# A change to a kernel

A Trainium2 kernel in raw Bass. Each change is traced through the code before it is run; then its result is given, and at the end why.

## The inputs

From the reference program:

~~~python
D_MODEL = 1024
BATCH = 1
SEQ = 512
DEPTH = 2
DEC_BATCH = 1
DEC_SEQ = 32
PAST_LEN = 256
CHUNK = 64
D_MIX = D_MODEL
D_POOL = D_MIX // 4
POOL_WINDOWS = (2, 4, 8, 16)
POOL_GROUP = D_POOL // len(POOL_WINDOWS)
POOL_HIST = max(POOL_WINDOWS) - 1
D_CONF = (D_MIX - D_POOL) // 2
CONF_WIDTH = 31
D_SC = D_MIX - D_POOL - D_CONF
SC_WIDTH = 3
D_IN = D_POOL + 2 * D_CONF + 3 * D_SC
PEER_HEADS = 8
PEER_NKEYS = 128
PEER_EXPERTS = PEER_NKEYS * PEER_NKEYS
PEER_TOPK = 16
PEER_DKEY = 128
PEER_DHALF = PEER_DKEY // 2
PEER_BLOCK = 128
EPS = 1e-6
kernel_name = 'hybrid_pool_conformer_shortconv_peer_step'
_drawn_inputs = setup_inputs
def setup_inputs(seed: int = 0) -> dict:
    key = jax.random.key(seed)
    ks = jax.random.split(key, 24)
    def nrm(k, shape, scale):
        return jax.random.normal(k, shape, jnp.float32) * scale
    return {
        'x_prompt': nrm(ks[0], (BATCH, SEQ, D_MODEL), 1.0),
        'x_sample': nrm(ks[1], (DEC_BATCH, DEC_SEQ, D_MODEL), 1.0),
        'state_pool': nrm(ks[2], (DEPTH, DEC_BATCH, POOL_HIST, D_POOL), 1.0),
        'state_dwconv': nrm(ks[3], (DEPTH, DEC_BATCH, CONF_WIDTH - 1, D_CONF), 0.5),
        'state_shortconv': nrm(ks[4], (DEPTH, DEC_BATCH, SC_WIDTH - 1, D_SC), 1.0),
        'g_mix': 1.0 + nrm(ks[5], (DEPTH, D_MODEL), 0.02),
        'w_in': nrm(ks[6], (DEPTH, D_MODEL, D_IN), D_MODEL ** -0.5),
        'w_pool': nrm(ks[7], (DEPTH, len(POOL_WINDOWS), POOL_GROUP, POOL_GROUP), POOL_GROUP ** -0.5),
        'pool_scale': 1.0 + nrm(ks[8], (DEPTH, D_POOL), 0.02),
        'w_dw': nrm(ks[9], (DEPTH, CONF_WIDTH, D_CONF), CONF_WIDTH ** -0.5),
        'b_dw': nrm(ks[10], (DEPTH, D_CONF), 0.02),
        'ln_g': 1.0 + nrm(ks[11], (DEPTH, D_CONF), 0.02),
        'ln_b': nrm(ks[12], (DEPTH, D_CONF), 0.02),
        'w_sc': nrm(ks[13], (DEPTH, SC_WIDTH, D_SC), SC_WIDTH ** -0.5),
        'w_out': nrm(ks[14], (DEPTH, D_MIX, D_MODEL), D_MIX ** -0.5),
        'g_ffn': 1.0 + nrm(ks[15], (DEPTH, D_MODEL), 0.02),
        'w_q': nrm(ks[16], (DEPTH, D_MODEL, PEER_HEADS * PEER_DKEY), D_MODEL ** -0.5),
        'sub_keys': nrm(ks[17], (DEPTH, PEER_HEADS, 2, PEER_NKEYS, PEER_DHALF), PEER_DHALF ** -0.5),
        'expert_u': nrm(ks[18], (DEPTH, PEER_EXPERTS, D_MODEL), D_MODEL ** -0.5),
        'expert_v': nrm(ks[19], (DEPTH, PEER_EXPERTS, D_MODEL), PEER_HEADS ** -0.5),
        'g_final': 1.0 + nrm(ks[20], (D_MODEL,), 0.02),
    }
def setup_inputs(seed=0):
    import zlib
    import numpy as np
    out = dict(_drawn_inputs(seed))
    spreads = {}
    factors = {'ln_b': 2.804, 'g_final': 2.953}
    for name, (base, spread) in spreads.items():
        noise = np.random.default_rng([zlib.crc32(name.encode()), seed]).standard_normal(out[name].shape)
        drawn = base * np.exp(spread * noise) if base else spread * noise
        out[name] = __import__('jax').numpy.asarray(drawn.astype(out[name].dtype))
    for name, factor in factors.items():
        out[name] = (out[name] * factor).astype(out[name].dtype)
    return out
~~~

## The kernel

This version passes the check below. Parts that the changes do not touch are left out, as marked.

~~~python
import math
from contextlib import ExitStack
import concourse.bass as bass
from concourse import mybir
ALU = mybir.AluOpType
ACT = mybir.ActivationFunctionType
AX = mybir.AxisListType
F32 = mybir.dt.float32
U32 = mybir.dt.uint32
I32 = mybir.dt.int32
P = 128
RING = 13
GROUP = 8
TICKS = 42
EPS = 1e-6
LOWEST = -3.0e38
NORM, NORM_ROWS, TURN_X, HT_SET, PROJ_A, PROJ_B, GATE_SIGMOID, HISTORY, GLU = 0, 1, 2, 3, 4, 6, 6, 6, 7
CONV, PROJ_C, KEEP_B, POOLING, TURN_B, POOL_MIX, SH_COPY, POOL_KEEP, SHORT, MEAN, CENTRE = 8, 8, 9, 9, 10, 10, 11, 11, 12, 12, 13
OUT_A, OUT_B, SQUARE, VAR, SCALE, SILU, REPEAT, OUT_C, STATES, X1 = 13, 14, 14, 15, 16, 17, 18, 18, 19, 19
# ... lines 20 to 25 stand in the diff
U_QUARTERS = ([8] * 4 + [16] * 2 + [6, 6, 1, 1, 1, 1, 8, 8] + [2] * 8 + [3, 3, 4, 3, 3],
              [4] * 8 + [2, 2, 2, 2, 8, 8, 4, 4] + [4, 6, 6, 8, 8] + [5, 5, 5, 6, 6, 5])
V_CLOSE = [2, 3, 3, 4, 4, 4] + [4] * 6 + [2] * 3
V_QUARTERS = ([0] * 5 + [32, 0, 2, 5, 5, 5, 5, 1, 1, 0, 2, 2, 1, 1, 1, 1, 2, 2, 2, 3, 3, 2] + V_CLOSE,
              [0] * 9 + [6, 6, 6, 2, 2, 2, 2, 0, 2, 1, 2, 1, 2, 2, 2, 3, 3, 2] + V_CLOSE)
# ... lines 31 to 37 stand in the diff
V_CONV = [1] * 8 + [6] * 4 + [0] * 13 + V_LATE
V_SHORT = [0.5] * 8 + [6] * 4 + [0] * 13 + V_LATE
V_LIGHT = [1] * 8 + [4] * 4 + [0.5] * 13 + V_LATE
V_OWN = {0: V_QUARTERS[0], 1: V_QUARTERS[1], 2: V_CONV, 3: V_LIGHT, 4: V_ALONE, 5: V_SHORT, 6: V_LIGHT, 7: V_ALONE, 8: V_SHORT}
U_END = [27, 27, 26, 26, 8, 26, 26, 8, 26, 26]
GELU, WEIGH, TURN = 0, 1, 2
V_PLAN = {0: [(0, 42, 0, 0, 128)], 1: [(0, 42, 1, 0, 96)],
          2: [(0, 25, 1, 96, 128), (29, 42, 2, 0, 56)],
          3: [(0, 25, 2, 56, 84), (25, 35, 2, 84, 128)], 4: [(0, 36, 3, 0, 128), (37, 42, 4, 0, 14)],
          5: [(1, 14, 4, 14, 32), (29, 42, 5, 0, 56)],
          6: [(0, 25, 5, 56, 84), (25, 35, 5, 84, 128)], 7: [(0, 36, 6, 0, 128), (37, 42, 7, 0, 14)],
          8: [(1, 14, 7, 14, 32), (29, 42, 8, 0, 56)], 9: [(0, 25, 8, 56, 128), (29, 42, 9, 0, 48)],
# ... lines 50 to 57 left out
def build(nc, A, O):
    DEPTH, D = A["g_mix"].shape
    SEQ, LS = A["x_prompt"].shape[1], A["x_sample"].shape[1]
    DP, DC, DSC = A["state_pool"].shape[3], A["state_dwconv"].shape[3], A["state_shortconv"].shape[3]
    HP, HC, HS = A["state_pool"].shape[2], A["state_dwconv"].shape[2], A["state_shortconv"].shape[2]
    NE = A["expert_u"].shape[1]
    HEADS, NK, DH = A["sub_keys"].shape[1], A["sub_keys"].shape[3], A["sub_keys"].shape[4]
    TOPK = 16
    KPICK = HEADS * TOPK
    DC8 = D // P
    CP, CC, CS = DP // P, DC // P, DSC // P
# ... lines 69 to 75 left out
    assert (CP, CC, CS, DC8, KPICK, NK, DH, COPIES, SPICK) == (2, 3, 3, 8, 128, 128, 64, 4, 32)
    assert sorted(ORDER) == [(l, k) for l in range(DEPTH) for k in range(TILES)]
    def layer(m):
        return ORDER[m][0]
# ... lines 80 to 83 left out
    def width(m):
        return LS if is_sample(m) else P
# ... lines 86 to 97 left out
    def upto(m, part=QUARTERS - 1):
        return QUARTERS + m if m else part + 1
    def weighed(m, part=QUARTERS - 1):
# ... lines 101 to 109 left out
    def above(m):
        return ORDER.index((layer(m) - 1, ORDER[m][1]))
# ... lines 112 to 118 left out
    def u_at(n, tick):
        if 0 <= n < QUARTERED:
            return [("u", n, r) for r in range(sum(U_QUARTERS[n][:tick]), sum(U_QUARTERS[n][:tick + 1]))]
        return [("u", n, r) for r in share(U_LONG if U_END[n] > 8 else U_WEIGHT, 0, U_END[n], 0, picks(n), tick)] if 0 <= n < ITEMS else []
# ... lines 123 to 125 left out
    def merged(some, others):
        both = [((i + 0.5) / len(part), p, key) for p, part in enumerate((some, others)) for i, key in enumerate(part)]
        return [key for _, _, key in sorted(both)]
    def opening():
        first, second = ([key for tick in ticks for key in u_at(0, tick)] for ticks in (range(4), range(4, 6)))
        some = [key for tick in range(6) for key in v_at(0, tick)]
        return first[:-PARKED - 1] + merged(first[-PARKED - 1:], some[:PARKED]) + merged(second, some[PARKED:])
    FETCHES = opening() + [key for n in range(ITEMS + 1) for tick in range(0 if n else 6, TICKS)
                           for key in v_at(n, tick) + u_at(n, tick)]
    AT = {key: i for i, key in enumerate(FETCHES)}
    assert len(AT) == sum(picks(v) + width(v) for v in range(ITEMS))
# ... lines 137 to 142 left out
    def last_v(v):
        return "v", v, width(v) - 1
# ... lines 145 to 149 left out
    def per_band(v):
        return width(v) // 4
    def bands(v):
        return 4 if is_sample(v) else 1
    def spread(v):
        return P if is_sample(v) else width(v)
    GROUPS = [(v, g) for v in range(ITEMS) for g in range(width(v) // GROUP)]
    def groups_at(n, tick):
        after = v_at(n, tick + 1) if tick + 1 < TICKS else v_at(n + 1, 0)
# ... lines 159 to 162 left out
    def weighed_at(n, tick):
        return [p for p in range(QUARTERS) if n < QUARTERED and tick == GELU_AT[n][p]]
    def loads_at(n, tick):
        return [(i, v) for i, (_, v, at, _) in enumerate(X_PLAN) if at == (n, tick)]
    def sums_at(n, tick):
        return [(i, v) for i, (what, v, _, at) in enumerate(X_PLAN) if at == (n, tick) and what != "norm"]
    def norms_at(n, tick):
        return [(i, v) for i, (what, v, _, at) in enumerate(X_PLAN) if at == (n, tick) and what != "sum"]
# ... lines 171 to 176 left out
    def banded(v, turned):
        size = width(v) // bands(v)
# ... lines 179 to 194 left out
    with ExitStack() as ctx:
# ... lines 196 to 199 left out
        def sem(name):
            return ctx.enter_context(nc.semaphore(name))
# ... lines 202 to 211 left out
        work = sb("work", [P, 1440])
        zbuf = sb("zbuf", [P, CC, HC + P])
# ... lines 214 to 223 left out
        best = sb("best", [P, KPICK])
        ident = sb("ident", [P, P])
# ... lines 226 to 229 left out
        chan = sb("chan", [P, DEPTH, CC, HC + 1 + 3 + HS + 1])
# ... lines 231 to 238 left out
        NCH = HC + 1 + 3 + HS + 1
        TAP, BIAS, LNG, LNB, STAP = 0, HC + 1, HC + 2, HC + 3, HC + 4
        TAP_LOADS = ((0, 16), (16, 24), (24, 28), (28, HC + 1))
        FIRST_TAPS = HC + 1 - 8
        PARTS = ((0, 3), (3, 5), (5, 7), (7, 8))
        upper = work[:, 0:1024]
        zc = work[:, 0:384].rearrange("p (c t) -> p c t", c=CC)
        sig = work[:, 384:768].rearrange("p (c t) -> p c t", c=CC)
        lnstd = work[:, 384:512]
        win_a = work[:, 384:384 + CP * (HP + P)].rearrange("p (c t) -> p c t", c=CP)
        win_b = work[:, 672:672 + CP * (HP + P)].rearrange("p (c t) -> p c t", c=CP)
        pdif = work[:, 960:1216].rearrange("p (c t) -> p c t", c=CP)
        shc = yT[:, CP + CC:DC8, :]
        qT = work[:, 0:1024].rearrange("p (h t) -> p h t", t=P)
        prod = rows[:, 5:9, :].rearrange("p r d -> p (r d)")[:, 0:(HC + 1) * P].rearrange("p (k t) -> p k t", t=P)
        prod01 = rows[:, 9:11, :].rearrange("p r d -> p (r d)").rearrange("p (k c t) -> p k c t", c=2, t=P)
        qT0 = rows[:, RING - 1, :].rearrange("p (h t) -> p h t", t=P)
        cand = work[:, 0:512].rearrange("p (h a b) -> p h a b", h=2, a=TOPK)
        left = work[:, 512:1024]
        onehot = [work[:, o:o + 512].rearrange("p (h s m) -> p h s m", h=2, s=TOPK) for o in (0, 512)]
        tv = work[:, 1024:1088].rearrange("p (h q k) -> p h q k", h=2, q=2)
        ti = work[:, 1088:1152].bitcast(U32).rearrange("p (h q k) -> p h q k", h=2, q=2)
        tif = work[:, 1152:1216].rearrange("p (h q k) -> p h q k", h=2, q=2)
        bj = work[:, 1216:1248].bitcast(U32).rearrange("p (h k) -> p h k", h=2)
        ab = work[:, 1248:1312].bitcast(U32).rearrange("p (q h k) -> p q h k", q=2, h=2)
        abf = work[:, 1312:1376].rearrange("p (q h k) -> p q h k", q=2, h=2)
        ij = work[:, 1376:1440].rearrange("p (q h k) -> p q h k", q=2, h=2)
# ... lines 266 to 275 left out
        p_conv = tri(psB[:, 0:384])
        p_mean, p_var = psB[:, 0:128], psB[:, 128:256]
        p_ya = tri(psB[:, 512:768])
        q0 = [tri(ps[:, o:o + 256]) for ps in (psB, psH) for o in (0, 512)]
        def scores0(pair, h, half, kept=False):
            o = 512 * half + 256 * (pair == 3) + NK * h
            return (psA, acc, x_out if kept else psB, x_out if kept else psB)[pair][:, o:o + NK]
        ids_turned = [psA[:, 0:LS], acc[:, 0:LS], psA[:, 0:LS], psA[:, 512:512 + LS]]
        between, last_place = psB[:, 768:768 + LS], psH[:, 0:LS]
        coef_turned = [[acc[:, 512:512 + LS], psA[:, 0:LS], between, last_place], [between] * 3 + [last_place]]
        p_u0 = tri(psH[:, 0:256])
        FIRST_STD = 14
        first_scale = stat[:, FIRST_STD + 1:FIRST_STD + 2]
# ... lines 289 to 294 stand in the diff
                       [(mbuf, c, HS) for c in range(CS)]
        s_const = sem("consts_made")
        s_ones = sem("vector_consts_made")
        s_prm = sem("taps_loaded")
        s_gn = sem("gains_loaded")
        s_gnT = sem("gains_turned")
        s_gnS = sem("gains_stored")
        s_u0 = sem("first_u_made")
        s_pAt = sem("u_val_gate_by_token_made")
        s_pAc = sem("u_val_gate_by_token_copied")
        s_p2 = sem("first_tap_products_made")
        s_pp = sem("first_tap_products_halved")
# ... lines 307 to 327 left out
        s_qry = sem("queries_made")
        s_sc2 = sem("last_scores_made")
        s_sck = sem("first_tile_last_scores_kept")
        s_hst = sem("states_loaded")
        s_hstT = sem("states_turned")
        s_hist = sem("histories_set")
        s_x = sem("x_loaded")
        s_std1 = sem("x_std")
        s_inv1 = sem("x_std_inverted")
        s_xn = sem("x_normed")
        s_t1 = sem("x_turned")
        s_hT = sem("hT_set")
# ... lines 340 to 345 stand in the diff
        s_var = sem("ln_sum_sq")
        s_lstd = sem("ln_std")
        s_xhat = sem("ln_normed")
        s_pd = sem("pool_diff")
        s_ya = sem("pool_mixed")
        s_sh = sem("s_h_copied")
        s_yp = sem("yT_pool_set")
        s_yb = sem("yT_conf_set")
        s_yc = sem("yT_short_set")
        s_yr = sem("yT_conf_repeated")
        s_nst = sem("new_states_turned")
        s_nsc = sem("new_states_copied")
# ... lines 358 to 395 left out
        def rows_of(m):
            k = ORDER[m][1]
            return slice(k * P, k * P + width(m))
        def x_source(m):
            if layer(m):
# ... lines 401 to 409 left out
        def _(sp):
            def load_params():
# ... lines 412 to 419 left out
                for name, r in (("b_dw", BIAS), ("ln_g", LNG), ("ln_b", LNB)):
# ... lines 421 to 440 left out
            def load_x(m):
# ... lines 442 to 446 left out
                if layer(m):
                    sp.wait_ge(s_xost, stored(above(m)))
                for q in range(loads(m)):
                    n = width(m)
                    sp.dma_start(xb[q * n:(q + 1) * n, :], x_source(m)).then_inc(s_x, 16)
            def load_states(m):
                l = layer(m)
                sp.wait_ge(s_idsT, upto(m - 1))
                sp.dma_start(upper[0:HP, 0:DP], A["state_pool"][l, 0]).then_inc(s_hst, 16)
                sp.dma_start(upper[0:HC, DP:DP + DC], A["state_dwconv"][l, 0]).then_inc(s_hst, 16)
                sp.dma_start(upper[0:HS, DP + DC:D], A["state_shortconv"][l, 0]).then_inc(s_hst, 16)
            def store_states(m):
                l, o = layer(m), "sample" if is_sample(m) else "prompt"
                sp.wait_ge(s_nsc, state_count(m))
                sp.dma_start(O["new_pool_" + o][l, 0], upper[0:HP, 0:DP]).then_inc(s_nso, 16)
                sp.dma_start(O["new_dwconv_" + o][l, 0], upper[0:HC, DP:DP + DC]).then_inc(s_nso, 16)
                sp.dma_start(O["new_shortconv_" + o][l, 0], upper[0:HS, DP + DC:D]).then_inc(s_nso, 16)
            def mixer(m, tick):
# ... lines 465 to 468 left out
                if tick == X1:
                    sp.wait_ge(s_x1, m + 1)
                    sp.dma_start(x_mid[rows_of(m), :], xb[0:width(m), :]).then_inc(s_xst, 16)
# ... lines 472 to 478 left out
            def edges(n, tick):
# ... lines 480 to 499 left out
                if n == SWITCH:
                    before = sum(layer(m) == 0 for m in range(ITEMS))
# ... lines 502 to 538 left out
        def _(pool):
# ... lines 540 to 548 left out
            def first_conv():
# ... lines 550 to 552 left out
                add_halves(prod[:, 16:HC + 1, :], HC + 1 - 16)
                nc.gpsimd.tensor_tensor(zc[:, CC - 1, :], prod[:, 0, :], prod[:, 16, :], ALU.add).then_inc(s_c2, 1)
                pool.wait_ge(s_p2, 3)
                add_halves(prod01, HC + 1 - FIRST_TAPS)
                pool.sem_inc(s_c1, 1)
            nc.gpsimd.memset(w_pool[:, :, :], 0.0).then_inc(s_wpz, 1)
            nc.gpsimd.memset(ident[:, :], 0.0).then_inc(s_const, 1)
            nc.gpsimd.iota(iota_i[:, :], pattern=[[1, TOPK]], base=0, channel_multiplier=0).then_inc(s_const, 1)
            pool.wait_ge(s_const, 2)
            nc.gpsimd.affine_select(out=ident[:, :], in_=ident[:, :], compare_op=ALU.not_equal, fill=1.0,
                                    base=0, pattern=[[-1, P]], channel_multiplier=1).then_inc(s_const, 1)
            first_conv()
            for at, (kind, m, i) in enumerate(FETCHES):
                j = at % RING
# ... lines 567 to 577 left out
                if at == RING - 1:
                    pool.wait_ge(s_sc2, 1)
                if at >= RING:
                    pool.wait_ge(s_free[j], at // RING)
# ... lines 582 to 585 left out
        def _(act):
# ... lines 587 to 592 left out
            def rms_std(src, junk, out, n, done):
                step(nc.scalar.activation(junk, src, ACT.Square, accum_out=stat[0:n, out:out + 1]))
                settle()
                nc.scalar.activation(stat[0:n, out + 1:out + 2], stat[0:n, out:out + 1], ACT.Sqrt,
                                     bias=eps[0:n, :], scale=1.0 / D).then_inc(done, 1)
            def norm_rows(m, col, inverted, done):
                act.wait_ge(inverted, m + 1)
                if m and col == 0:
                    act.wait_ge(s_h, m)
                nc.scalar.activation(xn, xb[:, :], ACT.Copy, scale=stat[:, col + 1:col + 2]).then_inc(done, 1)
            def keep_keys():
                act.wait_ge(s_ktT, 1)
                nc.scalar.copy(keys[:, :, :].rearrange("p h n -> p (h n)"), acc[:, :]).then_inc(s_kset, 1)
# ... lines 606 to 611 stand in the diff
                if tick == NORM:
                    act.wait_ge(s_x, x_loads(m))
                    if m:
                        act.wait_ge(s_idsT, upto(m - 1, 0))
                    rms_std(xb[:, :], psA[:, :], 0, P, s_std1)
                if tick == NORM_ROWS:
                    norm_rows(m, 0, s_inv1, s_xn)
                if tick == PROJ_A + 1 and m:
                    act.wait_ge(s_pAt, m)
                    if m == 1:
                        act.wait_ge(s_ids, routed(0, QUARTERS - 1))
                    nc.scalar.copy(upper, psB[:, :]).then_inc(s_pAc, 1)
# ... lines 624 to 629 stand in the diff
                if tick == (SH_COPY if m else KEEP_B):
                    if m:
                        act.wait_ge(s_pB, m)
                    else:
                        act.wait_ge(s_pC, 1)
                    nc.scalar.copy(shc[:, :, 0:L], p_sh[:, :, 0:L]).then_inc(s_sh, 1)
                if tick == POOL_KEEP:
                    act.wait_ge(s_ya, m + 1)
                    for c in range(CP):
                        step(nc.scalar.activation(yT[:, c, 0:L], p_ya[:, c, 0:L], ACT.Copy,
# ... lines 640 to 645 stand in the diff
                if tick == VAR:
                    act.wait_ge(s_var, m + 1)
                    nc.scalar.activation(lnstd[:, 0:L], p_var[:, 0:L], ACT.Sqrt, bias=eps[:, :],
                                         scale=1.0 / DC).then_inc(s_lstd, 1)
                if tick == SILU:
                    act.wait_ge(s_xhat, m + 1)
                    for c in range(CC):
                        step(nc.scalar.activation(yT[:, CP + c, 0:L], zc[:, c, 0:L], ACT.Silu,
                                                  bias=chan[:, l, c, LNB:LNB + 1], scale=chan[:, l, c, LNG:LNG + 1]))
                    settle()
                    act.sem_inc(s_yb, 1)
                if tick == STD2:
# ... lines 658 to 660 left out
                    else:
                        rms_std(xb[:, :], work[:, 0:D], FIRST_STD, P, s_std2)
# ... lines 663 to 667 left out
                if tick == SCORES:
# ... lines 669 to 672 left out
                    for q in range(2):
                        cols = slice(512 * q, 512 * q + 512)
                        nc.scalar.copy(xb[:, cols], psB[:, cols]).then_inc(s_qt, 1)
                    for q in range(2):
                        act.wait_ge(s_qtT, turned(m, q))
                        nc.scalar.copy(qT[:, 4 * q:4 * q + 4, :], tri(psA[:, 512 * q:512 * q + 512]))\
# ... lines 679 to 681 left out
            def exponents(m, part):
                act.wait_ge(s_e, upto(m, part))
                logit = best[:, columns(m, part, 1)]
                if m:
                    nc.scalar.activation(logit, logit, ACT.Exp).then_inc(s_exp, 1)
                else:
                    act.wait_ge(s_inv2, 1)
                    nc.scalar.activation(logit, logit, ACT.Exp, scale=first_scale).then_inc(s_exp, 1)
            def gelu_of(n, part=0):
# ... lines 691 to 694 left out
                else:
                    nc.scalar.activation(dots[:, cols], dots[:, cols], ACT.Gelu, scale=first_scale).then_inc(s_gelu, 1)
            def keep_coefficients(n):
                act.wait_ge(s_cturn, weighed(n))
                nc.scalar.copy(coefT[:, n % 2, 0:width(n)], psH[:, 0:width(n)]).then_inc(s_cT, 1)
            def keep_quarter(n, part):
                act.wait_ge(s_cturn, weighed(n, part))
                nc.scalar.copy(coefT[:, n, LS * part:LS * (part + 1)], coef_turned[n][part]).then_inc(s_cT, 1)
            def keep_scores():
                act.wait_ge(s_sc2, 1)
                act.wait_ge(s_k1st, 16)
                nc.scalar.copy(x_out[:, :], psB[:, :]).then_inc(s_sck, 1)
            def lay_out_quarter(v, g):
# ... lines 708 to 713 left out
                for q in range(COPIES):
# ... lines 715 to 717 left out
                    step(nc.scalar.copy(dst, src[:, 2 * g4:2 * g4 + 2, :]))
                settle()
                act.sem_inc(s_strip, 1)
            def lay_out(v, g):
# ... lines 722 to 726 left out
                if v == QUARTERED and g < 2:
                    for q in range(1, COPIES):
                        step(nc.scalar.copy(laid_off(q)[:, k % 2 * GROUP:(k % 2 + 1) * GROUP], strip[:, 0:GROUP]))
                    settle()
                dst, src = laid[:, k % 2 * GROUP:(k % 2 + 1) * GROUP], coefT[:, v % 2, 0:width(v)]
                dst = dst.rearrange("p (b a) -> p b a", a=4)
                src = src.rearrange("p (a b) -> p b a", a=4)[:, g * GROUP // 4:(g + 1) * GROUP // 4, :]
                nc.scalar.copy(dst, src).then_inc(s_strip, 1)
            def final_std(i, v):
# ... lines 736 to 740 left out
                rms_std(x_out[0:n, :], work[0:n, 0:D], final_column(v), n, s_fstd)
            def root_table():
                nc.scalar.activation(junk[:, :], eps[:, :], ACT.Sqrt)
            def first_products():
                act.wait_ge(s_z, 1)
                act.wait_ge(s_prmS, 1)
                step(nc.scalar.activation(prod[:, 0, :], zbuf[:, CC - 1, 0:P], ACT.Identity,
                                          bias=chan[:, 0, CC - 1, BIAS:BIAS + 1], scale=chan[:, 0, CC - 1, 0:1]))
                for k in range(1, HC + 1):
# ... lines 750 to 752 left out
                    step(nc.scalar.activation(prod[:, k, :], zbuf[:, CC - 1, k:k + P], ACT.Copy,
                                              scale=chan[:, 0, CC - 1, k:k + 1]))
                settle()
                act.sem_inc(s_p2, 1)
                for k in range(FIRST_TAPS, HC + 1):
                    for c in range(CC - 1):
                        step(nc.scalar.activation(prod01[:, k - FIRST_TAPS, c, :], zbuf[:, c, k:k + P], ACT.Copy,
                                                  scale=chan[:, 0, c, k:k + 1]))
                settle()
                act.sem_inc(s_p2, 1)
            def first_queries():
                for pair in range(HEADS // 2):
                    act.wait_ge(s_qry, pair + 1)
                    nc.scalar.copy(qT0[:, 2 * pair:2 * pair + 2, :], q0[pair])\
                        .then_inc(s_qT, 1)
            act.dma_start(xb[:, :], x_source(0)).then_inc(s_x, 16)
            for j, (k, e) in enumerate(PARTS):
# ... lines 770 to 780 left out
                    keep_keys()
                if tick == NORM2:
                    keep_second_keys()
            first_queries()
            keep_scores()
            exponents(0, 0)
            for n in range(ITEMS + 2):
                for tick in range(TICKS):
                    if (n, tick) == (0, 3):
                        exponents(0, 1)
                    if (n, tick) == (0, 5):
                        exponents(0, 2)
                        exponents(0, 3)
                    for part in weighed_at(n, tick):
                        gelu_of(n, part)
                        keep_quarter(n, part)
                    for v in ended(n, tick, GELU):
                        gelu_of(v)
                    for v in ended(n, tick, TURN):
                        keep_coefficients(v)
                    for i, v in norms_at(n, tick):
                        final_std(i, v)
                    if n + 1 < ITEMS:
                        mixer(n + 1, tick)
                    for v, g in groups_at(n, tick):
                        if v < QUARTERED:
                            lay_out_quarter(v, g)
                        else:
                            lay_out(v, g)
        @block.tensor
        def _(pe):
            def turn(out, in_, n=P):
                return nc.tensor.transpose(out, in_, ident[0:n, 0:n])
            def turn_tile(m, out, in_):
                if not is_sample(m):
                    return turn(out[:, 0:P], in_[:, :])
                for q in range(COPIES):
                    r = slice(q * LS, (q + 1) * LS)
                    last = nc.tensor.matmul(out[r, 0:LS], in_[r, 0:SPICK], ident[r, r], start=True, stop=True)
                return last
            def turn_quarter(out, in_, part):
                for q in range(COPIES):
                    last = nc.tensor.matmul(out[q * LS:(q + 1) * LS, :], in_[:, SPICK * part:SPICK * (part + 1)],
                                            ident[:, :].rearrange("p (j q) -> p q j", q=COPIES)[:, q, :],
# ... lines 825 to 841 left out
            def taps():
                pe.wait_ge(s_prm, 16 * (len(TAP_LOADS) + 4))
                for l in range(DEPTH):
                    for c in range(CC):
                        o = (l * CC + c) * 64
# ... lines 847 to 856 left out
            def project_out(m, c, start, stop):
                pe.wait_ge(s_wout, 16 * (layer(m) + 1))
# ... lines 859 to 865 left out
            def project(m, dst, first, k):
                pe.wait_ge(s_win[k // 2], 16 * (layer(m) + 1))
                for c in range(DC8):
                    o = first + c * P
                    last = nc.tensor.matmul(dst[:, c * P:c * P + width(m)], w_in[:, k, o:o + P], hT[:, k, 0:width(m)],
                                            start=k == 0 and c % 4 == 0, stop=k == DC8 - 1, skip_group_check=True)
                return last
            def mixer(m, tick):
                l = layer(m)
                L = width(m)
                if tick == NORM:
                    if is_sample(m):
                        pe.wait_ge(s_hst, 48 * samples(m))
                        for i, (_, _, n) in enumerate(STATE_CHUNKS):
# ... lines 880 to 892 left out
                if tick in (PROJ_A, PROJ_A + 1):
                    for k in range(4 * (tick - PROJ_A), 4 * (tick - PROJ_A) + 4):
                        pe.wait_ge(s_win[k // 2], 16 * (l + 1))
                        for half in (0, 512):
                            last = nc.tensor.matmul(psB[:, half:half + 512], hT[:, k, :], w_in[:, k, half:half + 512],
                                                    start=k == 0, stop=k == DC8 - 1, skip_group_check=True)
# ... lines 899 to 908 left out
                    pe.wait_ge(s_idsT, QUARTERS)
                    pe.wait_ge(s_cT, weighed(0, 1))
                if m and tick in (PROJ_B, PROJ_B + 1):
                    for k in range(4 * (tick - PROJ_B), 4 * (tick - PROJ_B) + 4):
                        for half in (0, 512):
                            nc.tensor.matmul(psA[:, half:half + 512], hT[:, k, :], w_in[:, k, D + half:D + half + 512],
                                             start=k == 0, stop=k == DC8 - 1, skip_group_check=True)
                        if k < DC8 - 1:
                            yield
                if tick == PROJ_C:
                    pe.wait_ge(s_z, m + 1)
                    for k in range(DC8):
# ... lines 921 to 926 stand in the diff
                        last = turn(psA[:, c * P:(c + 1) * P], hT[:, c, :])
                    last.then_inc(s_pB, 1)
                    yield
                if tick == POOL_MIX:
                    if m == 2:
                        pe.wait_ge(s_cT, weighed(1, 0))
                    pe.wait_ge(s_wp, 16 * (l + 1) * len(WINDOWS))
                    pe.wait_ge(s_pd, m + 1)
                    for c in range(CP):
                        last = nc.tensor.matmul(p_ya[:, c, 0:L], w_pool[:, c, :], pdif[:, c, 0:L],
                                                start=True, stop=True)
                    last.then_inc(s_ya, 1)
# ... lines 939 to 944 stand in the diff
                    last.then_inc(s_mean, 1)
                if tick == OUT_A:
                    pe.wait_ge(s_yc, m + 1)
                    project_out(m, 0, True, False)
                    yield
                    project_out(m, 1, False, False)
                if tick == OUT_B:
                    project_out(m, 5, False, False)
                    yield
                    project_out(m, 6, False, False)
                if tick == VAR:
                    pe.wait_ge(s_sq, m + 1)
                    for c in range(CC):
                        last = nc.tensor.matmul(p_var[:, 0:L], ones[:, :], sig[:, c, 0:L],
                                                start=c == 0, stop=c == CC - 1)
# ... lines 960 to 962 left out
                if tick == OUT_C:
                    if outputs_state(m):
                        pe.wait_ge(s_lstd, m + 1)
                        for i, (buf, c, n) in enumerate(STATE_CHUNKS):
                            last = turn(psB[0:n, i * P:(i + 1) * P], buf[:, c, L:L + n])
# ... lines 968 to 994 left out
                if tick in (QUERY, QUERY + 1):
# ... lines 996 to 998 left out
                    for k in range(4 * (tick - QUERY), 4 * (tick - QUERY) + 4):
                        for half in (0, 512):
                            last = nc.tensor.matmul(psB[:, half:half + 512], hT[:, k, :], w_q[:, k, half:half + 512],
                                                    start=k == 0, stop=k == DC8 - 1, skip_group_check=True)
# ... lines 1003 to 1006 left out
                if tick == SCORES:
# ... lines 1008 to 1017 left out
                    for q, dst, made in ((0, psB, s_sc), (1, psA, s_sc2)):
                        yield
                        pe.wait_ge(s_qT, copied(m, q))
                        for h in range(4 * q, 4 * q + 4):
                            for half in range(2):
                                r = slice(half * DH, (half + 1) * DH)
                                to, t, o = dst, slice(0, P), 512 * half + NK * (h % 4)
                                if is_sample(m):
                                    to, t, o = psB, slice(h // 2 * LS, (h // 2 + 1) * LS), 512 * half + NK * (h % 2)
                                last = nc.tensor.matmul(to[t, o:o + NK], qT[r, h, t], keys[r, h, :],
# ... lines 1028 to 1047 left out
            def add_tokens(some):
                for _, v, i in some:
                    at = AT["v", v, i]
# ... lines 1051 to 1059 left out
                    first = (k % 2 * GROUP + i % GROUP + 1) * LS - 1 - (QUARTERS * b if v < QUARTERED else b)
                    start, stop = i < 4, i + 4 >= width(v)
                    parts, n = max(2, sections(v)), sections(v)
                    for s in range(parts):
                        g, c, e = (a + 4 // n * s) % 4, D // parts * s, D // parts * (s + 1)
                        last = nc.tensor.matmul(acc[LS * g:LS * (g + 1), c:e], strip[:, first:first + LS],
                                                rows[:, at % RING, c:e], start=start, stop=stop,
                                                skip_group_check=True)
                    last.then_inc(s_free[at % RING], 1)
            def first_projection():
                pe.wait_ge(s_hT, 1)
                def gated(part):
                    pe.wait_ge(s_win[part], 16)
                    for k in range(*PARTS[part]):
                        for c in range(CP, DC8):
                            last = nc.tensor.matmul(psB[:, c * P:(c + 1) * P], w_in[:, k, c * P:(c + 1) * P], hT[:, k, :],
                                                    start=k == 0 and c in (CP, 4), stop=k == DC8 - 1,
                                                    skip_group_check=True)
                    return last
                def pooled(part):
                    for k in range(*PARTS[part]):
                        for c in range(CP):
                            last = nc.tensor.matmul(p_u0[:, c, :], w_in[:, k, c * P:(c + 1) * P], hT[:, k, :],
                                                    start=k == 0 and c == 0, stop=k == DC8 - 1, skip_group_check=True)
# ... lines 1084 to 1097 left out
            def first_queries():
                pe.wait_ge(s_hT2a, 1)
                pe.wait_ge(s_wq, 16)
                def queries(pair):
                    for k in range(DC8):
                        if k == 4 and pair == 0:
                            pe.wait_ge(s_hT2, 1)
                        for h in (2 * pair, 2 * pair + 1):
                            last = nc.tensor.matmul(q0[pair][:, h % 2, :], w_q[:, k, h * P:(h + 1) * P], hT[:, k, :],
                                                    start=k == 0 and h % 2 == 0, stop=k == DC8 - 1,
                                                    skip_group_check=True)
# ... lines 1109 to 1154 left out
            for n in range(ITEMS + 1):
                for tick in range(TICKS):
# ... lines 1157 to 1161 left out
                    if (n, tick) == (0, GELU_AT[0][0] + 1):
                        turn_quarter_coefficients(0, 0)
                    for part in weighed_at(n, tick):
                        if part and not (n, tick) == (0, GELU_AT[0][0]):
# ... lines 1166 to 1171 left out
                    some = 8 if (n, tick) == (0, 5) else 4
                    if n + 1 < ITEMS:
                        for _ in mixer(n + 1, tick):
                            if tokens:
                                add_tokens(tokens[:some])
                                tokens = tokens[some:]
                    for i in range(0, len(tokens), some):
                        add_tokens(tokens[i:i + some])
                    if (n, tick) == (1, GELU_AT[1][0]):
                        turn_quarter_coefficients(1, 0)
        @block.vector
        def _(dve):
# ... lines 1184 to 1193 left out
            def consts():
# ... lines 1195 to 1201 left out
                for g, w in enumerate(WINDOWS):
# ... lines 1203 to 1213 left out
                dve.wait_ge(s_gnS, 1)
            def channels():
                dve.wait_ge(s_prmT, 1)
                nc.vector.tensor_copy(
                    chan[:, :, :, :].rearrange("p l c r -> p (l c) r"),
                    acc[:, 0:DEPTH * CC * 64].rearrange("p (g r) -> p g r", r=64)[:, :, 0:NCH]).then_inc(s_prmS, 1)
                dve.wait_ge(s_prmS, 1)
            def invert_std(col, n=P):
                return nc.vector.reciprocal(stat[0:n, col + 1:col + 2], stat[0:n, col + 1:col + 2])
            def scale_turned(ps_src, l, first, c=0, e=DC8):
                return nc.vector.tensor_tensor(
                    hT[:, c:e, :], ps_src[:, c * P:e * P].rearrange("p (c t) -> p c t", t=P),
# ... lines 1226 to 1236 stand in the diff
                        if k == 0:
                            step(nc.vector.tensor_scalar(p_conv[:, c, 0:L], z, w, chan[:, l, c, BIAS:BIAS + 1],
                                                         ALU.mult, ALU.add))
                        else:
                            to = zc if k == HC else p_conv
                            step(nc.vector.scalar_tensor_tensor(out=to[:, c, 0:L], in0=z, scalar=w,
                                                                in1=p_conv[:, c, 0:L], op0=ALU.mult, op1=ALU.add))
            def histories(m):
                for buf, h in ((zbuf, HC), (ubuf, HP), (mbuf, HS)):
                    if first_tile(m):
                        chain(nc.vector.memset(buf[:, :, 0:h], 0.0))
# ... lines 1248 to 1250 left out
            def pool_windows(m):
                L = width(m)
                E = HP + L
# ... lines 1254 to 1260 left out
                for g, w in enumerate(WINDOWS):
                    r, c = slice(64 * (g % 2), 64 * (g % 2) + 64), g // 2
                    step(nc.vector.scalar_tensor_tensor(
                        out=pdif[r, c, 0:L], in0=sums[g][r, c, HP:E], scalar=1.0 / w,
# ... lines 1265 to 1275 left out
            def repeat(first, end):
                step(nc.vector.tensor_copy(
                    yT[:, first:end, LS:P].rearrange("p c (q t) -> p c q t", t=LS),
                    yT[:, first:end, 0:LS].unsqueeze(2).to_broadcast([P, end - first, COPIES - 1, LS])))
            def short_conv(m):
                l, L = layer(m), width(m)
# ... lines 1282 to 1284 left out
                step(nc.vector.tensor_tensor(mbuf[:, 0:2, HS:HS + L], p_sc01[:, :, 0:L], shc[:, 0:2, 0:L], ALU.mult))
                dve.wait_ge(s_yp, m + 1)
                step(nc.vector.tensor_tensor(mbuf[:, 2:3, HS:HS + L], p_sc2[:, :, 0:L], shc[:, 2:3, 0:L], ALU.mult))
                settle()
                yield
                for k in range(HS + 1):
                    for c in range(CS):
                        x, w = mbuf[:, c, k:k + L], chan[:, l, c, STAP + k:STAP + k + 1]
                        settle(CS - 1 if k else 0)
                        if k == 0:
                            step(nc.vector.tensor_scalar(sums[:, c, 0:L], x, w, None, ALU.mult))
                        else:
                            step(nc.vector.scalar_tensor_tensor(out=(shc if k == HS else sums)[:, c, 0:L], in0=x, scalar=w,
                                                                in1=sums[:, c, 0:L], op0=ALU.mult, op1=ALU.add))
                settle()
                chain(nc.vector.tensor_tensor(yT[:, CP + CC:DC8, 0:L], p_sb[:, :, 0:L], shc[:, :, 0:L], ALU.mult))
                if is_sample(m):
                    dve.wait_ge(s_yp, m + 1)
                    repeat(0, CP)
                    repeat(CP + CC, DC8)
                    settle()
                dve.sem_inc(s_yc, 1)
            def top16(some):
                back = len(some) - 1
                n = 512 // len(some)
                rest = [left[:, i * n:i * n + values.shape[-1]] for i, (values, _, _) in enumerate(some)]
                for values, out_v, _ in some:
                    step(nc.vector.max(out_v[:, 0:8], values))
                for values, out_v, out_i in some:
# ... lines 1314 to 1316 left out
                for (values, out_v, _), r in zip(some, rest):
                    step(nc.vector.match_replace(r, out_v[:, 0:8], values, LOWEST))
                yield
                for (_, out_v, _), r in zip(some, rest):
                    settle(back)
                    step(nc.vector.max(out_v[:, 8:16], r))
                for (_, out_v, out_i), r in zip(some, rest):
# ... lines 1324 to 1326 left out
            def top_keys(m, pair):
                q = pair // 2
                src = psA if q else psB
                some = [(h, half) for h in range(2) for half in range(2)]
# ... lines 1331 to 1337 left out
                yield from top16([(src[:, o:o + NK] if m else scores0(pair, h, half, True), tv[:, h, half, :], ti[:, h, half, :])
                                  for h, half in some for o in (512 * half + NK * (2 * (pair % 2) + h),)])
                chain(nc.vector.tensor_copy(tif[:, :, :, :], ti[:, :, :, :]))
            def top_sums(m, pair):
# ... lines 1342 to 1346 left out
                yield from top16([(cand[:, h, :, :].rearrange("p a b -> p (a b)"),
                        best[:, (2 * pair + h) * TOPK:(2 * pair + h + 1) * TOPK], bj[:, h, :])
                       for h in range(2)])
            def experts(m, pair):
# ... lines 1351 to 1376 left out
                chain(nc.vector.tensor_scalar(ids[:, o:o + SPICK], idf[m][:, o:o + SPICK],
                                              float(layer(m) * NE), None, ALU.add))
                dve.sem_inc(s_ids, 1)
            def logits(m, part=0):
                cols = columns(m, part, 1)
                heads = (cols.stop - cols.start) // TOPK
                b3 = best[:, cols].rearrange("p (h k) -> p h k", k=TOPK)
# ... lines 1384 to 1387 left out
            def turned_ids(m):
# ... lines 1389 to 1391 left out
                chain(nc.vector.tensor_scalar(idsT[:, m % 2, 0:width(m)], psA[:, 0:width(m)], float(layer(m) * NE),
                                              None, ALU.add))
                dve.sem_inc(s_idsT, 1)
            def turned_quarter(part):
                dve.wait_ge(s_iT, upto(0, part))
                chain(nc.vector.tensor_scalar(idsT[:, 0, LS * part:LS * (part + 1)], ids_turned[part],
                                              float(layer(0) * NE), None, ALU.add))
                dve.sem_inc(s_idsT, 1)
            def softmax(m, part=0):
                cols = columns(m, part, 1)
                heads = (cols.stop - cols.start) // TOPK
                b3 = best[:, cols].rearrange("p (h k) -> p h k", k=TOPK)
# ... lines 1404 to 1442 left out
            def mixer(m, tick):
                l, L = layer(m), width(m)
# ... lines 1445 to 1447 left out
                if tick == HT_SET:
                    if is_sample(m):
# ... lines 1450 to 1452 left out
                        step(nc.vector.tensor_copy(zbuf[:, :, 0:HC], ph[:, CP:CP + CC, 0:HC]))
                        step(nc.vector.tensor_copy(mbuf[:, :, 0:HS], ph[:, CP + CC:DC8, 0:HS]))
# ... lines 1455 to 1459 left out
                if tick == HISTORY:
# ... lines 1461 to 1465 left out
                    step(nc.vector.tensor_copy(ubuf[:, :, HP:HP + L], (p_u if m else p_u0)[:, :, 0:L]))
                    if m == 0:
                        settle()
                if tick == GLU:
                    dve.wait_ge(s_sig, m + 1)
                    chain(nc.vector.tensor_tensor(zbuf[:, :, HC:HC + L], p_val[:, :, 0:L], sig[:, :, 0:L], ALU.mult))
                    dve.sem_inc(s_z, 1)
# ... lines 1473 to 1475 left out
                if CONV <= tick < CONV + CONV_TICKS:
                    yield from taps(m, (taps_of if m else first_taps_of)(tick))
                    if tick == CONV + CONV_TICKS - 1:
                        settle()
                        if m == 0:
                            dve.wait_ge(s_c1, 1)
                            chain(nc.vector.tensor_tensor(zc[:, 0:CC - 1, :], p_conv[:, 0:CC - 1, :], prod01[:, 0, :, :],
# ... lines 1483 to 1487 left out
                if tick == CENTRE:
                    dve.wait_ge(s_mean, m + 1)
                    nc.vector.scalar_tensor_tensor(
                        out=zc[:, :, 0:L], in0=p_mean[:, 0:L].unsqueeze(1).to_broadcast([P, CC, L]),
                        scalar=-1.0 / DC, in1=zc[:, :, 0:L], op0=ALU.mult, op1=ALU.add).then_inc(s_d, 1)
                if tick == SCALE:
                    dve.wait_ge(s_lstd, m + 1)
                    chain(nc.vector.reciprocal(lnstd[:, 0:L], lnstd[:, 0:L]))
                    nc.vector.tensor_tensor(zc[:, :, 0:L], zc[:, :, 0:L],
                                            lnstd[:, 0:L].unsqueeze(1).to_broadcast([P, CC, L]), ALU.mult)\
                        .then_inc(s_xhat, 1)
                if tick == REPEAT and is_sample(m):
                    dve.wait_ge(s_yb, m + 1)
                    repeat(CP, CP + CC)
                    settle()
                    dve.sem_inc(s_yr, 1)
                if tick == STATES and outputs_state(m):
                    dve.wait_ge(s_nst, state_count(m))
                    dve.wait_ge(s_yb, m + 1)
                    for n, cols in ((HP, slice(0, DP)), (HC, slice(DP, DP + DC)), (HS, slice(DP + DC, D))):
# ... lines 1508 to 1580 left out
            for tick in (CONV, CONV + 1, CONV + 2, SHORT, CONV + 3):
# ... lines 1582 to 1639 left out
~~~

## The check

Each version is built for the chip and then run in the instruction-level simulator with its race detector on. The run must end, and the outputs must be finite and agree with the reference within bounds. A version can fail by a data race, a semaphore race, a deadlock, NaN or inf, wrong values, a read of memory that it has not written, or a refusal by the build. The simulator fills memory that was never written with NaN and refuses most reads of bytes that still belong to an earlier tile.

## Change 1, to the kernel above

~~~diff
--- before.py
+++ after.py
@@ -20,6 +20,8 @@
 STD2, NORM2, TURN_X1, HT2_SET, QUERY, SCORES, ROUTE, FINISH, LOAD_X = 20, 21, 22, 23, 24, 26, 27, 39, 28
 TURN_H = 40
 CONV_TICKS = 4
+SHARED = 3
+PIECE = 4
 QUARTERS = 4
 QUARTERED = 2
 GELU_AT = ((4, 6, 14, 27), (8, 16, 21, 27))
@@ -31,7 +33,7 @@
 PARKED = 3
 ORDER = [(0, 0), (0, 1), (0, 2), (0, 3), (0, 4), (1, 0), (1, 1), (1, 4), (1, 2), (1, 3)]
 U_WEIGHT = [0, 5, 5, 6, 7, 7, 7, 7] + [0] * 34
-U_LONG = [0, 6, 6, 7, 7, 8, 7, 8, 0, 0, 0, 0, 1, 6, 6] + [5] * 9 + [7, 7] + [0] * 16
+U_LONG = [0, 5, 5, 6, 6, 6, 6, 6, 5, 5, 5, 5, 4, 4, 4] + [4] * 9 + [6, 6] + [0] * 16
 V_WEIGHT = [4, 3, 3, 2, 3, 3, 3, 3, 6, 7, 7, 7, 6] + [2] * 11 + [3, 3, 3, 5] + [5] * 11 + [3, 3, 3]
 V_ALONE = [2, 2, 2, 2, 3, 3, 3, 3, 7, 8, 7, 7, 5, 2, 3, 2, 3, 2, 4, 2, 2, 2, 2, 2, 6, 6, 2] + [4] * 8 + [2, 0, 4, 4, 2, 2, 2]
 V_LATE = [3, 3, 3, 5] + [5] * 10 + [3, 3, 3]
@@ -289,6 +291,10 @@
         TAPS = HC // CONV_TICKS + 1
         def taps_of(tick):
             return range(TAPS * (tick - CONV), min(TAPS * (tick - CONV + 1), HC + 1))
+        products = [zc[:, c, :] for c in range(SHARED)] + [best[:, :], work[:, 1216:1216 + P]]
+        def shared_taps(m, tick):
+            first = SHARED * (HC + 1) * (m - 1)
+            return [(first + SHARED * k + c, k, c) for k in taps_of(tick) for c in range(SHARED)]
         def first_taps_of(tick):
             return range(6 * (tick - CONV), min(6 * (tick - CONV + 1), FIRST_TAPS))
         STATE_CHUNKS = [(ubuf, c, HP) for c in range(CP)] + [(zbuf, c, HC) for c in range(CC)] + \
@@ -340,6 +346,9 @@
         s_sig = sem("gate_sigmoid")
         s_z = sem("glu_set")
         s_zc = sem("conv_done")
+        s_tp = sem("tap_products_made")
+        s_ts = sem("tap_products_added")
+        s_zk = sem("conv_sums_copied")
         s_mean = sem("ln_sum")
         s_d = sem("ln_centred")
         s_sq = sem("ln_squared")
@@ -606,6 +615,23 @@
             def keep_second_keys():
                 act.wait_ge(s_ktT, 2)
                 nc.scalar.copy(x_out[:, :], psA[:, :]).then_inc(s_k1, 1)
+            def tap_products(m, tick):
+                l, L = layer(m), width(m)
+                if tick == CONV:
+                    act.wait_ge(s_z, m + 1)
+                for i, k, c in shared_taps(m, tick):
+                    if i >= len(products):
+                        act.wait_ge(s_ts, i - len(products) + 1)
+                    to, z, w = products[i % len(products)][:, 0:L], zbuf[:, c, k:k + L], chan[:, l, c, k:k + 1]
+                    if k == 0:
+                        nc.scalar.activation(to, z, ACT.Identity, bias=chan[:, l, c, BIAS:BIAS + 1], scale=w)\
+                            .then_inc(s_tp, 1)
+                    else:
+                        nc.scalar.activation(to, z, ACT.Copy, scale=w).then_inc(s_tp, 1)
+            def keep_conv(m):
+                L = width(m)
+                act.wait_ge(s_ts, SHARED * (HC + 1) * m)
+                nc.scalar.copy(zc[:, 0:SHARED, 0:L], p_conv[:, 0:SHARED, 0:L]).then_inc(s_zk, 1)
             def mixer(m, tick):
                 l = layer(m)
                 L = width(m)
@@ -624,6 +650,8 @@
                 if tick == GATE_SIGMOID:
                     act.wait_ge(s_pA, m + 1)
                     nc.scalar.activation(sig[:, :, 0:L], p_gate[:, :, 0:L], ACT.Sigmoid).then_inc(s_sig, 1)
+                if m and CONV <= tick < CONV + CONV_TICKS:
+                    tap_products(m, tick)
                 if tick == KEEP_B and m:
                     act.wait_ge(s_pC, m + 1)
                     nc.scalar.copy(hT[:, :, :], tri(psA[:, :])).then_inc(s_pBc, 1)
@@ -640,6 +668,8 @@
                                                   scale=gain[:, l, 2 * DC8 + c:2 * DC8 + c + 1]))
                     settle()
                     act.sem_inc(s_yp, 1)
+                    if m:
+                        keep_conv(m)
                 if tick == SQUARE:
                     act.wait_ge(s_d, m + 1)
                     nc.scalar.activation(sig[:, :, 0:L], zc[:, :, 0:L], ACT.Square).then_inc(s_sq, 1)
@@ -921,6 +951,13 @@
                         last = nc.tensor.matmul(p_sc2[:, 0, 0:L], w_in[:, k, 2 * D:D_IN], hT[:, k, 0:L],
                                                 start=k == 0, stop=k == DC8 - 1)
                     last.then_inc(s_pC, 1)
+                if m and CONV <= tick < CONV + CONV_TICKS:
+                    for at, (i, k, c) in enumerate(shared_taps(m, tick)):
+                        if at % PIECE == 0 and (at or tick == CONV):
+                            yield
+                        pe.wait_ge(s_tp, i + 1)
+                        nc.tensor.matmul(p_conv[:, c, 0:L], ident[:, :], products[i % len(products)][:, 0:L],
+                                         start=k == 0 and c == 0, stop=k == HC, skip_group_check=True).then_inc(s_ts, 1)
                 if tick == TURN_B and m:
                     pe.wait_ge(s_pBc, m)
                     for c in range(DC8):
@@ -939,6 +976,8 @@
                 if tick == MEAN:
                     pe.wait_ge(s_yp, m + 1)
                     pe.wait_ge(s_zc, m + 1)
+                    if m:
+                        pe.wait_ge(s_zk, m)
                     for c in range(CC):
                         last = nc.tensor.matmul(p_mean[:, 0:L], ones[:, :], zc[:, c, 0:L],
                                                 start=c == 0, stop=c == CC - 1)
@@ -1226,11 +1265,12 @@
                     gain[:, l, first + c:first + e].unsqueeze(2).to_broadcast([P, e - c, P]), ALU.mult)
             def taps(m, some):
                 l, L = layer(m), width(m)
-                chunks = CC if m else CC - 1
-                for k in some:
-                    if k % 3 == 2:
+                own = range(SHARED, CC) if m else range(CC - 1)
+                chunks = len(own)
+                for k in some if own else ():
+                    if m or k % 3 == 2:
                         yield
-                    for c in range(chunks):
+                    for c in own:
                         z = zbuf[:, c, k:k + L]
                         w = chan[:, l, c, k:k + 1]
                         settle(chunks - 1 if k else 0)
~~~

### Trace

1. Hunks in the diff's order.
 - Constants: `SHARED = 3`, `PIECE = 4`.
 - `U_LONG`: new weights for fetching u rows per tick; touches `FETCHES` and `AT`.
 - `products`: five buffers, namely three `zc` chunks (work 0:384), `best`, and work 1216:1344. `shared_taps` numbers the taps.
 - Semaphores `s_tp`, `s_ts`, `s_zk`.
 - ACT `tap_products` and `keep_conv`; read `zbuf`, `chan` and `p_conv`, write the products and `zc`.
 - ACT mixer: `tap_products` at ticks 8 to 11, `keep_conv` at tick 11.
 - PE mixer: matmuls of `ident` with the products into `p_conv` (psB 0:384, one bank).
 - PE MEAN: extra wait on `s_zk`.
 - DVE `taps`: for m > 0 its own chunk range is empty.

2. Constants and `U_LONG`. HC is 30, so TAPS = 30 // 4 + 1 = 8, and the ticks take 8, 8, 8 and 7 taps. The list has 1 + 7 + 4 + 3 + 9 + 2 + 16 = 42 entries, matching TICKS. `share` scales it, and its body is left out; the printed assert on `len(AT)` guards the totals. Ticks 8 to 11 now carry u rows where they had zeros, which matches DVE losing its taps.

3. Numbering. For m = 1, first = 0, and tick 8 gives i = 0..23, tick 9 24..47, tick 10 48..71, tick 11 72..92. For m = 2, first = 93. ACT waits `s_ts >= i - 4` from i = 5 on. At i = 5 it needs 1, the matmul that read buffer 0; at i = 93 (buffer 3) it needs 89, which finished with m = 1. PE waits `s_tp >= i + 1`. Each semaphore has one incrementing engine, whose instructions complete in order, so the counts name the right buffer.

4. Do the product buffers hold live data? `zc` overlays `upper`, but ACT has waited `s_pA` before the sigmoid and `s_z` before the first product. Work 1216:1344 starts where `pdif` (960:1216) ends and overlays `bj`, `ab` and part of `abf`, whose use by the previous item precedes `s_z` in DVE's program. For `best`, the question is whether the softmax weights still sit there when the gelu output is weighed, at ticks 14 and 27 of item 0. The lines of `softmax` and of the weighing are left out, so this stays unsettled on the printed text.

5. PSUM. `p_conv` is psB 0:384, inside one 2 KiB bank. Only k = 0, c = 0 has start, which clears that bank's bits; chunks 1 and 2 then overwrite at k = 0 and every later tap adds. The Trainium skill's PSUM page gives exactly this for `first_mm` used once per bank. The operands are SBUF fp32 and the output is PSUM, legal for PE. `p_ya` and `between` are in psB's other bank.

6. `keep_conv` waits `s_ts >= 93 * m`, so all matmuls of m are complete before ACT reads the bank and overwrites `zc`. MEAN waits `s_zk >= m` before writing `p_mean` in the same bank. CENTRE follows `s_mean`. These are ordered.

7. DVE: `own = range(3, 3)` is empty, so the loop is over `()`; the function stays a generator. Whoever else needs `s_zc` gets it from the tick-11 code, partly left out.

8. New cross-engine waits are now looked at for cycles, since ACT and PE depend on each other inside a single tick. First trip: n = 0, m = 1, tick 8. ACT's loop body runs `weighed_at(n, tick)` first, then `mixer(n + 1, tick)`. `GELU_AT[0]` is (4, 6, 14, 27), so nothing precedes `tap_products(1, 8)`. PE waits `s_tp >= 1`, ACT supplies it, PE raises `s_ts`; both advance through 93 taps. At tick 9 ACT's KEEP_B follows the products and PE's TURN_B at tick 10 needs it, in the right order. This trip closes.

9. Second trip: n = 1, m = 2, tick 8. `GELU_AT[1]` is (8, 16, 21, 27), so `weighed_at(1, 8)` is [0]. ACT executes, before `mixer(2, 8)`, `gelu_of(n, part)` and `keep_quarter(n, part)`. The latter begins with `act.wait_ge(s_cturn, weighed(n, part))` for item 1, part 0. What raises `s_cturn` to that count?

10. On PE at (1, 8), the loop over `weighed_at` turns only under `if part and not ...`; part 0 is falsy, so nothing is turned there. The turn of this quarter is after the mixer and after the remaining tokens: `if (n, tick) == (1, GELU_AT[1][0]): turn_quarter_coefficients(1, 0)`. Earlier turns cover item 0's quarters, the latest at tick 27 of n = 0; the next turns of item 1 are at ticks 16 and later. The fifth quarter's turn can therefore come only from that final line.

11. Before that line, PE runs `mixer(2, 8)`. PROJ_C needs only `s_z`. Then comes the new `pe.wait_ge(s_tp, i + 1)` with i = 93, that is `s_tp >= 94`. After m = 1, `s_tp` is 93. The 94th increment is the first `tap_products(2, 8)` activation, which ACT issues only in `mixer(2, 8)`, behind its wait on `s_cturn`. ACT's queue is in order, and so is PE's instruction stream at a wait; PE's reordering as the Trainium skill describes it is only of weight loads. PE waits for ACT's product, ACT waits for PE's turn.

12. Could something else break the cycle? The yield ahead of the first piece only inserts `add_tokens`, not the turn. The body of `weighed` is left out, but for ACT's own copy of `coef_turned[1][0]` to be correct it must count the turn of that quarter. Before the change nothing in PE's tick 8 ahead of that turn waited on ACT's tick 8 work, so placing the turn last was harmless; the new taps make it circular.

13. Weighing. The cycle at n = 1, tick 8 depends on program order alone and is met on every schedule. The question over `best` is open and, if real, would give only wrong values in a run that never ends. The forecast is a hang between ACT, waiting on `s_cturn`, and PE, waiting on `s_tp`, while the mixer of item 2 starts its shared taps.

Verdict before the run: it deadlocks (chance of passing: 4 in 100).

### Result

The version deadlocked.

~~~text
DeadlockException: Deadlock detected!
simulate(): machine quiescent with 45 timeline(s) still parked — deadlock:
  core 0 I-13241: parked on SemWait { wait: SyncWait { sync_type: semaphore, id: 150, ant_name: Some("tap_products_made"), wait_mode: sem_ge_imm, wait_value: Some(94), wait_reg: None }, receive_overhead_ns: 29 }
  core 0 I-1563: parked on SemWait { wait: SyncWait { sync_type: semaphore, id: 208, ant_name: Some("row_done_4"), wait_mode: sem_ge_imm, wait_value: Some(23), wait_reg: None }, receive_overhead_ns: 8 }
  core 0 I-20611: parked on SemWait { wait: SyncWait { sync_type: semaphore, id: 196, ant_name: Some("row_landed_5"), wait_mode: sem_ge_imm, wait_value: Some(384), wait_reg: None }, receive_overhead_ns: 7 }
[cut]
~~~

## Trying a fix

Steps 9 to 11 found it: I-13241 is parked on "tap_products_made" for 94, the first product of item 2. The message is cut before `s_cturn`. The repair can let ACT make the products before `keep_quarter(1, 0)`; moving that copy keeps PE's order of PSUM writes.

~~~diff
--- before.py
+++ after.py
@@ -824,5 +824,6 @@
                     for part in weighed_at(n, tick):
                         gelu_of(n, part)
-                        keep_quarter(n, part)
+                        if (n, tick) != (1, GELU_AT[1][0]):
+                            keep_quarter(n, part)
                     for v in ended(n, tick, GELU):
                         gelu_of(v)
@@ -833,4 +834,6 @@
                     if n + 1 < ITEMS:
                         mixer(n + 1, tick)
+                    if (n, tick) == (1, GELU_AT[1][0]):
+                        keep_quarter(1, 0)
                     for v, g in groups_at(n, tick):
                         if v < QUARTERED:
~~~

ACT now issues the gelu, all 24 products of tick 8 and then the copy, so PE can leave its taps and reach the turn. The copy still precedes `groups_at(1, 8)` and PE's `s_cT` wait at `POOL_MIX` of item 2, and the counts keep their order. The open risk is `best`: if the weighing reads softmax weights there, the products destroy them and the run ends with wrong values or a race. Chance of passing: 62 in 100.

The patched version passed the check.

The pass confirms that nothing else in the simulated run fails behind the hang; the forecast's risk over `best` did not show. The patched version was not run on a chip. The patch cures the fault: it removes one side of the cycle and adds no semaphore. It gives up the early copy of that one quarter, which now stands behind the tick's products. That the counts keep their order also rests on `weighed` and `ended`, whose bodies are left out; the pass bears it out for the simulated run.

## Why change 1 failed

An in-order engine must not wait for another engine's result ahead of work which that engine needs first. The rule comes from the code's order; by the Trainium skill's PSUM page ScalarE's queue is strict FIFO and matmuls run in program order, so a chip would hang too (not run). Before the change DVE did the taps, and PE's printed tick-8 work ahead of the turn needed no ACT work of that tick.

The trace in hindsight. The forecast of the trace was right. Steps 9 to 11 decided it, and they hold.

Step 8's "nothing precedes" holds for `weighed_at` only; the body of `ended`, and the table `X_PLAN` that `norms_at` reads, are left out. Step 10 reads the printed `if part and not` line, with lines after it left out, and step 12 rests on the unseen body of `weighed`. Step 4's claim about the use of work 1216:1344 also rests on left-out lines.

The deadlock left step 4's doubt over `best` open. The patched version, which leaves `products` alone and passes, settles it for the simulator only.

To carry over. When work moved between engines adds a wait inside a tick, follow each wait, through as many engines as it leads, in every tick where other work joins, and check that it does not lead back to an increment that stands behind the same wait.
